# A change to a kernel

A Trainium2 kernel in raw Bass. Each change is traced through the code before it is run; then its result is given, and at the end why.

## The inputs

From the reference program:

~~~python
D_MODEL = 1024
BATCH = 1
SEQ = 512
DEPTH = 2
D_MLSTM = D_MODEL
N_MLSTM_HEADS = 4
MLSTM_HEAD_DIM = D_MLSTM // N_MLSTM_HEADS
D_CONV = D_MODEL
N_CONV_GROUPS = 8
D_MIX = D_MLSTM + D_CONV
D_IN_PROJ = 2 * D_MLSTM + 2 * D_CONV
MLSTM_CONV_K = 4
CONFORMER_CONV_K = 31
CHUNK = 128
D_FF = 4 * D_MODEL
N_ADA = 6
EPS = 1e-6
DEPTH_2 = 1
GRID_W = 64
CTX_LEN = 256
CONV_W = 1024
CONV_K = 3
N_HEADS = 16
HEAD_DIM = 64
ATTN_W = N_HEADS * HEAD_DIM
WIN_ROWS_MAX = 8
WIN_COLS = 16
ROPE_BASE = 10000.0
N_BRANCH = 2
IN_SIZES = [CONV_W] * 4 + [ATTN_W] * 4 + [D_MODEL] * N_BRANCH
IN_COLS = sum(IN_SIZES)
K_OFF = 4 * CONV_W + ATTN_W
V_END = 4 * CONV_W + 3 * ATTN_W
_drawn_inputs = setup_inputs
def setup_inputs(seed=0):
    out = dict(first_inputs(seed))
    for name, value in second_inputs(seed + 1).items():
        if name != "x":
            out[name + "_2"] = value
    return out
def setup_inputs(seed=0):
    import zlib
    import numpy as np
    out = dict(_drawn_inputs(seed))
    spreads = {}
    factors = {'b_conv_m': 4.333,
     'g_mh': 3.238,
     'b_dw': 3.922,
     'b_cn': 7.292,
     'conv_b_2': 8.0,
     'rpb_2': 8.0}
    for name, (base, spread) in spreads.items():
        noise = np.random.default_rng([zlib.crc32(name.encode()), seed]).standard_normal(out[name].shape)
        drawn = base * np.exp(spread * noise) if base else spread * noise
        out[name] = __import__('jax').numpy.asarray(drawn.astype(out[name].dtype))
    for name, factor in factors.items():
        out[name] = (out[name] * factor).astype(out[name].dtype)
    return out
~~~

## The kernel

This version passes the check below. Parts that the changes do not touch are left out, as marked.

~~~python
from collections import deque
from contextlib import ExitStack
import numpy as np
import concourse.bass as bass
from concourse import mybir
F32 = mybir.dt.float32
BF16 = mybir.dt.bfloat16
F32R = mybir.dt.float32r
ALU = mybir.AluOpType
ACT = mybir.ActivationFunctionType
AX = mybir.AxisListType
P = 128
# ... lines 13 to 15 left out
DEPTH = 2
HEADS, HEAD_D = 4, 256
CONV_M, CONV_G = 4, 31
# ... lines 19 to 23 left out
ROWS = T // GRID
# ... lines 25 to 27 left out
CH_COLS = P // ROWS
N_CH = T // P
K_COLS = 32
K_START = [0, 8, 24, 32]
TOEP = 48
RPB_W = 64
# ... lines 34 to 36 left out
RAW, HL, PIECE = 4, 2, 1024
# ... lines 38 to 53 left out
    def mark(self, *key):
        self.count += self.step
        assert self.place.setdefault(key, self.count) == self.count, key
        return self.sem
    def at(self, *key):
        return self.sem, self.place.get(key, 0)
# ... lines 60 to 64 left out
    def wait_ge(self, sem, value):
        if isinstance(self.e, Dry):
            return
        assert value > 0, sem.name
        if self.seen.get(sem.name, 0) < value:
            self.seen[sem.name] = value
            self.engine.wait_ge(sem, value)
# ... lines 72 to 77 stand in the diff
def weight_plan(A):
    plan = []
    def gemm_blocks(key, w, row0, kt, col0, groups, between=(), first=0):
        between = deque(between)
        for g in range(groups):
            for kh in range(kt // 4):
                row = row0 + 512 * ((kh + first) % (kt // 4))
                plan.append(block((key, g, kh), w[row:row + 512, col0 + g * 512:col0 + g * 512 + 512], True))
                if between:
                    plan.append(between.popleft())
        plan.extend(between)
        plan[:] = [b for b in plan if b]
    def gemv_blocks(key, w, g0, g1):
# ... lines 91 to 97 stand in the diff
        for pair in range(4):
            for kh in range(2):
                plan.append(two_ranges((f"glu{l}{pair}", 0, kh),
                                       [w_in[512 * kh:512 * kh + 512, col + 256 * pair:col + 256 * pair + 256]
                                        for col in (GLU_B, GLU_A)]))
                plan.extend(some(1, rest))
        for half in range(2):
            gemm_blocks(f"x_m{l}{half}", w_in, 0, DT, X_M + 512 * half, 1, some(2, rest))
            gemm_blocks(f"z{l}{half}", w_in, 0, DT, Z + 512 * half, 1, some(2, rest))
            for h in (2 * half, 2 * half + 1):
                wq, wk, wv = (A[w][l, h].rearrange("(k p) n -> p k n", p=P) for w in ("w_q", "w_k", "w_v"))
# ... lines 109 to 117 stand in the diff
            q = int(step[-1])
            if step[:2] == "up":
                gemm_blocks(f"{step}_{l}", A["w_ff1"][l], 0, DT, q * 1024, 2, some(4, follow))
            else:
                gemm_blocks(f"{step}_{l}", A["w_ff2"][l], q * 1024, DT, 0, 2, some(4, follow))
    w2 = A["w_in_2"][0]
    for key, col in (("q2", 4096), ("k2", 5120), ("v2", 6144), ("g_b", 9216), ("z_b", 7168)):
        gemm_blocks(key, w2, 0, DT, col, 2)
    gemm_blocks("w_out_attn", A["w_out_attn_2"][0], 0, DT, 0, 2)
    for half in range(2):
        for key, col in (("z_a", 3072), ("b_gate", 0), ("c_gate", 1024), ("x_in", 2048)):
# ... lines 129 to 175 left out
def build(nc, A, out):
    ctx = ExitStack()
    with ctx:
        signals = []
        def signal(name, step=1):
            signals.append(Signal(ctx.enter_context(nc.semaphore(name)), step))
            return signals[-1]
        base = (nc.sbuf_base + 63) // 64 * 64
        n_arena = (nc.sbuf_usable_end - base) // 32 * 32
        ctx.enter_context(nc.sbuf_tensor("arena", [P, n_arena // 4 - 16], F32))
        def at(name, slot, shape, dtype=F32, part=0):
            return nc.alloc_sbuf_tensor_at(name, shape, dtype, offset=base + int(slot * SLOT) + 4 * part)
# ... lines 188 to 190 left out
        raw = [at(f"w_raw{i}", 2 * i, [P, PIECE]) for i in range(RAW)]
# ... lines 192 to 201 left out
        ones = at("ones", 103, [P, P], part=128)
# ... lines 203 to 214 left out
        mod2, mod2c = column(24), column(16)
        s_mix, s_mlp, g_mixo, g_mlpo = ([column(8) for _ in range(DEPTH)] for _ in range(4))
        s_2, s_2c, g_2o = column(8), column(8), column(8)
        cact = column(56)
        stage = at("param_rows", 90, [P, 9, P])
        x_tok = at("x_tok", 80, [P, N_CH, D])
        gemv_row = [at(f"gemv_row{i}", 101 + i, [P, T]) for i in range(2)]
# ... lines 222 to 299 left out
        w_landed = [signal(f"w_landed{i}", 16) for i in range(RAW)]
        first_landed = {blk: signal("w_first_landed{}{}".format(*blk), 16) for blk in w_first}
        first_done = signal("w_first_products")
        raw_free = [ctx.enter_context(nc.semaphore(f"raw_free{i}")) for i in range(RAW)]
        full = signal("bank_full")
        consts, rot_ready = signal("constants"), signal("rotation_ready")
        params_ready, cact_ready = signal("params_ready"), signal("cact_ready")
# ... lines 307 to 312 stand in the diff
        h_tmp, h_hi_ready, h_ready = signal("h_scaled"), signal("h_hi_ready"), signal("h_ready")
        glu_gate, conv_in, pad_ready = signal("glu_gate"), signal("conv_in"), signal("pad_ready")
        tap, tap_product, pool_tap = signal("vector_tap"), signal("tap_product"), signal("pool_tap")
        xm_hi_ready, xm_f, xm_lo_ready = signal("xm_hi_ready"), signal("xm_f"), signal("xm_lo_ready")
        conv4_first = signal("conv4_first_tap")
# ... lines 318 to 353 left out
        plan = weight_plan(A)
        piece_no, n_pieces, slot_of, n_split = {}, 0, {}, 0
        for key, pieces, is_split in plan:
# ... lines 357 to 361 left out
        split_keys = [key for key, _, is_split in plan if is_split]
        split_by_vector = [(key, 0, 1) for key in (*(f"up0_{l}" for l in range(DEPTH)), "glu10", "q2")]
        read_by = {}
        class Banks:
            def __init__(self):
                self.free, self.open, self.ends, self.of, self.before = list(range(8)), {}, [None] * 8, {}, {}
            def take(self, key, drained):
                i = self.free.pop(0)
                if self.ends[i] is not None:
                    before, which = self.ends[i]
# ... lines 372 to 379 stand in the diff
                self.ends[i] = drained
                self.free.append(i)
            def release(self, key):
                self.free.append(self.open.pop(key))
            def close(self, key):
                self.release(key)
                return full.mark(*key)
        class Feed:
            def __init__(self, make):
                self.make, self.next, self.ready, self.pieces = make, 0, set(), 0
            def step(self):
                key, pieces, is_split = plan[self.next]
# ... lines 392 to 423 left out
        class Gemv:
            targets = {"ada0": [(mod[0], 48)], "ada1": [(mod[1], 48)], "mod2": [(mod2, 24), (mod2c, 16)]}
            def __init__(self):
                self.waiting = []
            def goals(self, name, g):
                return [dst for dst, n in self.targets[name] if 4 * g < n]
            def drained(self, name, g):
                return mod_ready, (name, len(self.goals(name, g)) - 1, g)
            def take(self):
                while self.waiting:
                    yield self.waiting.pop(0)
        class Taps:
            def __init__(self, taps, do):
                self.taps, self.do, self.n, self.limit = taps, do, 0, 0
            def run(self, n):
                for _ in range(min(n, self.limit - self.n)):
                    self.do(*self.taps[self.n])
                    self.n += 1
        banks = Banks()
# ... lines 443 to 445 left out
            return (ssum, sq_ring[1], sq_ring[0])[n % 3]
        def half_of(bank, s):
            if s is None:
                return banks.of[bank][:, :], full.at(*bank)
            n = bank[-1]
# ... lines 451 to 458 stand in the diff
                    ps = banks.of[bank] if kh else banks.take(bank, gemv.drained(name, g))
                    c0 = 8 if name == "mod2" else 0
                    pe.wait_ge(*cact_ready.at())
                    pe.wait_ge(*consts.at("cact_pad"))
                    for n in range(2):
                        pe.wait_ge(*w_landed[(p + n) % RAW].at(p + n))
                    for n in range(2):
                        s = (p + n) % RAW
                        for k in range(2):
                            j = 2 * n + k
                            m = pe.e.matmul(ps[32 * j:32 * j + 32, :], cact[:, c0 + 4 * kh + j:c0 + 4 * kh + j + 32],
                                            raw[s][:, 512 * k:512 * k + 512], start=kh == 0, stop=kh == 1)
                        m.then_inc(raw_free[s], 1)
                    if kh:
                        gemv_rows.waiting.append((name, g))
            def first_products(g):
                bank = ("gemv", "ada0", g)
                ps = banks.take(bank, gemv.drained("ada0", g))
                pe.wait_ge(*cact_ready.at())
                pe.wait_ge(*consts.at("cact_pad"))
                for kh in range(2):
                    pe.wait_ge(*first_landed[g, kh].at())
                    for j in range(4):
                        m = pe.e.matmul(ps[32 * j:32 * j + 32, :], cact[:, 4 * kh + j:4 * kh + j + 32],
                                        w_first[g, kh][:, j, :], start=kh == 0, stop=kh == 1)
                m.then_inc(first_done.mark(g), 1)
# ... lines 485 to 490 stand in the diff
                pe.wait_ge(*consts.at("gemv_sel"))
                for n in range(4):
                    m = pe.e.matmul(banks.of[bank][:, w * n:w * n + w], gemv_row[g % 2][:, n * P:(n + 1) * P],
# ... lines 494 to 500 stand in the diff
                for n in range(len(plan_pieces[key])) if pieces is None else pieces:
                    p = piece_no[key] + n
                    pe.wait_ge(raw_free[p % RAW], p // RAW + 1)
            plan_pieces = {key: pieces for key, pieces, _ in plan}
            def three(ps, t, c0, hi, lo, first, last):
                pe.e.matmul(ps, w_lo[t][:, c0:c0 + P], hi, start=first, stop=False, skip_group_check=True)
                pe.e.matmul(ps, w_hi[t][:, c0:c0 + P], lo, start=False, stop=False, skip_group_check=True)
                return pe.e.matmul(ps, w_hi[t][:, c0:c0 + P], hi, start=False, stop=last, skip_group_check=True)
            def gemm_steps(key, group, kt, rhs, bank, drained, ctx_rhs=None, ctx_bank=None, ctx_drained=None,
                           late=False):
                tiles = [4 * group + m for m in range(4)]
                ps = [None if late else banks.take(bank(n), drained(n)) for n in tiles]
# ... lines 513 to 515 left out
                for kh in range(n_kh):
# ... lines 517 to 521 left out
                    for ks in [range(4)] if whole else [range(2), range(2, 4)]:
                        block_ready(blk, range(2) if whole else [ks[0] // 2])
                        for m in range(4):
                            for k in ks:
                                yield
                                if ps[m] is None:
                                    ps[m] = banks.take(bank(tiles[m]), drained(tiles[m]))
# ... lines 529 to 564 left out
            def columns_of_params(which, tiles):
                ps = banks.take(("params", which), (params_ready, (which,)))
                pe.wait_ge(*params_landed.at())
                pe.wait_ge(*consts.at("ident"))
                for n, t in enumerate(tiles):
                    m = pe.e.transpose(ps[:, n * P:(n + 1) * P], stage[:, t, :], ident[:, :])
                m.then_inc(banks.close(("params", which)), 1)
            def mean_square(c):
                ps = banks.take(("mean_square", c), (rstd_ln, (c, 1)))
                pe.wait_ge(*consts.at("ones"))
# ... lines 575 to 582 left out
                m.then_inc(banks.close(("mean_square", c)), 1)
                feed.prefetch()
            def finish_square(c):
                ps = banks.take(("sum_square", c), (rstd_ln, (c, "post", 1)))
                pe.wait_ge(*sq_added.at(c, "post", DT - 1, 1))
                pe.e.matmul(ps[:, :], ones[:, :], ssum[:, :], start=True, stop=True).then_inc(
                    banks.close(("sum_square", c)), 1)
            def finish_half(c, s):
# ... lines 591 to 597 left out
                pe.e.matmul(ps[:, HALF[s]], ones[:, :], sq_ring[1][:, HALF[s]], start=False, stop=True).then_inc(
# ... lines 599 to 616 left out
            def last_group(last, beside_b):
                key, kt, rhs, bank, drained = last
                n_kh = kt // 4
                def take_pairs(s):
                    return [banks.take((*bank(n), s), drained(n + 1, s)) for n in (4, 6)]
# ... lines 622 to 633 left out
                for j in range(2):
# ... lines 635 to 637 left out
                    for two in range(2):
                        block_ready(blk, [two])
                        for m in range(4):
# ... lines 641 to 643 left out
                            if j and two and m % 2:
                                mm.then_inc(banks.close((*bank(4 + m - 1), 0)), 1)
                if pair[1] is None:
                    pair[1] = take_pairs(1)
                for j in range(2):
                    kh = n_kh - 2 + j
                    blk = (key, 1, kh)
                    for m in range(4):
# ... lines 652 to 656 left out
                        if j and m % 2:
                            mm.then_inc(banks.close((*bank(4 + m - 1), 1)), 1)
# ... lines 659 to 663 left out
            def seam(c, last, c2, first, beside=None):
# ... lines 665 to 668 left out
                key, rhs, bank, drained = first
                ps = [banks.take(bank(m), drained(m)) for m in range(4)]
# ... lines 671 to 692 left out
                for m in range(4):
# ... lines 694 to 697 left out
                    mm.then_inc(banks.close(bank(m)), 1)
# ... lines 699 to 702 left out
            def head(l, hd, step):
# ... lines 704 to 707 left out
                if step == 0:
                    for jj in range(2):
# ... lines 710 to 715 left out
                        mt.then_inc(banks.close(("v_t", l, hd, jj)), 1)
# ... lines 717 to 735 left out
                elif step == 3:
# ... lines 737 to 739 left out
                    for i in range(N_CH):
# ... lines 741 to 745 left out
                        m.then_inc(banks.close(("hv", l, hd, i)), 1)
                elif step == 4:
                    for m in range(2):
# ... lines 749 to 752 left out
                        mt.then_inc(banks.close(("h_t", l, hd, m)), 1)
            def conv_norm(l, i, step):
                if step == 0:
                    ps = banks.take(("cn_mean", l, i), (cn_mid, (l, i)))
                    pe.wait_ge(*((pool_tap if i == 7 else tap).at(l, i, CONV_G - 1)))
                    pe.e.matmul(ps[:, :], ones[:, :], conv_acc[i][:, :], start=True, stop=True).then_inc(
                        banks.close(("cn_mean", l, i)), 1)
                elif step == 1:
                    ps = banks.take(("cn_var", l, i), (cn_ln, (l, i)))
                    pe.wait_ge(*cn_sq.at(l, i))
                    pe.e.matmul(ps[:, :], ones[:, :], a_sq[i % 2][:, :], start=True, stop=True).then_inc(
                        banks.close(("cn_var", l, i)), 1)
# ... lines 765 to 768 left out
            def rope_bank(key, n):
                ps = banks.take(("rot", key, n), (rope_sin, (key, n)))
                pe.wait_ge(*rope_raw.at(key, n))
                pe.wait_ge(*rot_ready.at())
                pe.e.matmul(ps[:, :], rot[:, :], raw_t[n % 3][:, :], start=True, stop=True).then_inc(
                    banks.close(("rot", key, n)), 1)
            def layer(l):
# ... lines 776 to 782 stand in the diff
                    gemm(f"x_m{l}{half}", 0, DT, h, lambda n: ("x_m", l, 4 * half + n),
                         lambda n: (conv4_first, (l, 4 * half + n)))
                    gemm(f"z{l}{half}", 0, DT, h, lambda n: ("z", l, 4 * half + n),
                         lambda n: (z_gate, (l, 4 * half + n)))
                    for hd in (2 * half, 2 * half + 1):
# ... lines 788 to 791 left out
                        for s in (2, 0, 1):
                            for m in range(2):
# ... lines 794 to 802 left out
                                mm.then_inc(banks.close(bank), 1)
# ... lines 804 to 812 left out
                mm.then_inc(banks.close(bank), 1)
# ... lines 814 to 819 left out
                pe.wait_ge(*consts.at("gate_sel"))
# ... lines 821 to 831 left out
                m.then_inc(banks.close(("c_col", l)), 1)
# ... lines 833 to 836 left out
                m.then_inc(banks.close(("em_col", l)), 1)
# ... lines 838 to 843 left out
                for what, *which in order:
                    if what == "head":
                        head(l, *which)
                    elif what == "norm":
                        conv_norm(l, *which)
                    elif what == "out":
                        for _ in range(which[0]):
                            next(steps)
                for _ in steps:
                    pass
                c = f"mlp{l}"
                h = h_tile(c)
                seam(f"mix{l}", (f"w_out{l}", 2 * DT, mixed, lambda n: ("w_out", l, n),
                                 lambda n, s: (y_copied, (f"mix{l}", n, s))),
# ... lines 858 to 863 stand in the diff
                        if step[:2] == "up":
                            gemm(f"{step}_{l}", g, DT, h, lambda n: ("up", l, q, n), lambda n: (f_ready, (l, q, n)))
                        else:
                            gemm(f"{step}_{l}", g, DT, f_tile(q), lambda n: ("down", l, q, n),
                                 lambda n: (y_copied, (c, n, 1)) if q == 0 else (y_added, (c, q, n, 1)))
                last = (f"down3_{l}", DT, f_tile(3), lambda n: ("down", l, 3, n),
                        lambda n, s: (y_added, (c, 3, n, s)))
                if l < DEPTH - 1:
                    seam(c, last, f"mix{l + 1}", (f"glu{l + 1}0", h_tile(f"mix{l + 1}"), glu_bank(l + 1, 0),
# ... lines 873 to 876 left out
            def attention_scores(u):
# ... lines 878 to 885 left out
                for t, part in enumerate(PAIR):
                    pe.e.matmul(ps[t][:, NB:], q2[e2][part, i * P:(i + 1) * P], kc[part, e2, :], start=True,
                                stop=True).then_inc(banks.close(("scores2", u, t)), 1)
            def attention_turn(u):
                for t in range(2):
# ... lines 891 to 895 left out
                    m.then_inc(banks.close(("turn", u, t)), 1)
            def attention_values(u):
# ... lines 898 to 908 left out
                if i == N_CH - 1:
                    m.then_inc(banks.close(bank), 1)
                else:
                    m.then_inc(attn_read.mark(u), 1)
            def tile_steps(key, group, rhs, bank, drained):
                feed.both(key, group)
                blocks = [(key, group, kh) for kh in range(2)]
                for part in GATE_PARTS[group]:
                    tiles = [4 * group + m for m in part]
                    ps = [banks.take(bank(n), drained(n)) for n in tiles]
                    for kh, blk in enumerate(blocks):
                        block_ready(blk)
                        for i, m in enumerate(part):
                            for k in range(4):
# ... lines 923 to 929 left out
                                if kh == 1 and k == 3:
                                    read_by[blk, 0] = read_by[blk, 1] = full, bank(tiles[i])
                                    mm.then_inc(banks.close(bank(tiles[i])), 1)
                                yield
                feed.prefetch()
            def out_bank(j):
                for half in range(2):
# ... lines 937 to 941 left out
                    m.then_inc(banks.close(("out", j, half)), 1)
            def second():
# ... lines 944 to 955 left out
                def context(n):
                    if n < DT:
# ... lines 958 to 961 left out
                        m.then_inc(banks.close(("ctx_t", n)), 1)
                    elif 12 <= n < 12 + DT:
# ... lines 964 to 970 left out
                        else:
                            m.then_inc(banks.close(bank), 1)
# ... lines 973 to 977 left out
                def v_bank(n):
                    for half in range(2):
                        ps = banks.take(("v_t2", n, half), (v_ready, (n, half)))
                        pe.wait_ge(*v_copied.at(n, N_CH - 1))
                        for w in range(4):
                            i, rows_half = (4 * half + w) // 2, (4 * half + w) % 2
                            src = v_f[:, i, 4 * rows_half:4 * rows_half + 4, :].rearrange("p r c -> p (r c)")
                            m = pe.e.transpose(ps[:, w * P:(w + 1) * P], src, ident[:, :])
                        m.then_inc(banks.close(("v_t2", n, half)), 1)
                def vc_bank(u2):
# ... lines 988 to 994 left out
                    m.then_inc(banks.close(("vc_t", u2)), 1)
# ... lines 996 to 1026 left out
                for half in range(2):
                    for key, drained in (("z_a", za_silu), ("b_gate", za_gated), ("c_gate", cg_ready),
                                         ("x_in", u_ready)):
                        gemm(f"{key}{half}", 0, DT, h, lambda n: (key, 4 * half + n),
                             lambda n: (drained, (4 * half + n,)))
# ... lines 1032 to 1048 left out
            for f in range(DT):
# ... lines 1050 to 1053 left out
                m.then_inc(banks.close(("x_t", f)), 1)
# ... lines 1055 to 1065 left out
        def scalar_program():
            def feed_piece(key, n, piece, is_split, p):
                s = p % RAW
                if is_split:
                    t = slot_of[key]
                    size = sum(part[1] or PIECE // 2 for part in piece)
                    place = slice(PIECE * n, PIECE * n + size)
                    act.wait_ge(*w_landed[s].at(p))
                    b = split_keys.index(key)
                    if b >= HL:
# ... lines 1076 to 1082 stand in the diff
                for name, g, p in gemv.take():
                    act.wait_ge(raw_free[p % RAW], p // RAW + 1)
                    row_copy(name, g)
            def row_copy(name, g):
                if len(copied) >= 2:
                    act.wait_ge(*full.at("gemv", *copied[-2]))
                copied.append((name, g))
                act.e.activation(gemv_row[g % 2][:, :], banks.of["gemv", name, g][:, :], ACT.Copy).then_inc(
# ... lines 1091 to 1113 left out
            def finish_rstd(key, bank, dst, s=None):
                act.wait_ge(*(full.at(*bank) if s is None else full.at(*bank, s)))
                act.wait_ge(*consts.at("eps"))
                ps, cut = banks.of[bank], HALF[s] if s is not None else slice(0, dst.shape[1])
                dst = ps[:, cut] if dst is None else dst
                act.e.activation(dst, ps[:, cut], ACT.Ln, bias=eps_col, scale=1.0 / D).then_inc(rstd_ln.mark(*key), 1)
                act.wait_ge(*rstd_ln.at(*key))
                act.e.activation(dst, dst, ACT.Exp, scale=-0.5).then_inc(rstd_ready.mark(*key), 1)
            def mean_square(c):
                act.e.preload_act_table_set(LN_EXP)
                for n in range(DT):
# ... lines 1125 to 1132 left out
                    dst = ssum if n == 0 else sq_ring[n % 2]
                    act.e.activation(dst[:, :], x[n], ACT.Square).then_inc(squared.mark(c, n, 1), 1)
# ... lines 1135 to 1234 left out
            def conv_norm(l, i, step):
                p, acc, r = par[l], conv_acc[i][:, :], i % 2
                if step == 0:
                    act.wait_ge(*cn_mid.at(l, i))
                    act.wait_ge(*full.at("gates", l))
                    act.e.activation(a_sq[r][:, :], acc, ACT.Square).then_inc(cn_sq.mark(l, i), 1)
# ... lines 1241 to 1250 left out
                else:
                    act.wait_ge(*cn_scaled.at(l, i))
                    act.e.activation(acc, acc, ACT.Silu, bias=p[:, B_CN + i:B_CN + i + 1]).then_inc(
# ... lines 1254 to 1257 left out
            def layer(l):
# ... lines 1259 to 1268 left out
                def pool_product(i, k):
                    w = p[:, W_DW + 8 * k + i:W_DW + 8 * k + i + 1]
                    src = a_pad[i][:, k:k + T]
# ... lines 1272 to 1295 left out
                waiting = []
# ... lines 1297 to 1312 left out
                def silu_xc(keep):
                    while len(waiting) > keep:
                        n = waiting.pop(0)
                        j = n % 4
                        acc = acc4[j][:, :]
# ... lines 1318 to 1450 left out
            def second():
# ... lines 1452 to 1571 left out
                waiting = []
                def cv_hi(keep):
                    while len(waiting) > keep:
                        n = waiting.pop(0)
                        act.wait_ge(*conv3.at(n, "gated"))
                        act.e.activation(cv[n][0][:, :], ac[n % 4][:, :], ACT.Copy).then_inc(cv_hi_ready.mark(n), 1)
                for half in range(2):
# ... lines 1579 to 1581 left out
                    gemm(f"x_in{half}", 0, DT, lambda n: waiting.append(4 * half + n), lambda: cv_hi(1))
# ... lines 1583 to 1624 left out
            act.e.activation(cact[:, 0:24], par2[:, 72:96], ACT.Silu).then_inc(cact_ready.mark(), 1)
# ... lines 1626 to 1633 left out
            first_row(1)
            for l in range(DEPTH):
                layer(l)
            second()
        def attn_free(n):
# ... lines 1639 to 1645 stand in the diff
                    w = len(goals)
                    b = par2[:, 4 * g:4 * g + 4] if name == "mod2" else par[int(name[-1])][:, 4 * g:4 * g + 4]
                    dve.wait_ge(*full.at("gemv", name, g))
                    dve.wait_ge(*params_ready.at(1))
                    for a, dst in enumerate(goals):
# ... lines 1651 to 1663 stand in the diff
                        if pump:
# ... lines 1665 to 1671 stand in the diff
                dve.wait_ge(*col_step.latest())
                dve.e.tensor_tensor(dst, dst, g, ALU.mult).then_inc(col_step.mark(name, 1), 1)
            def gate_columns(dst, g, gt, name):
                dve.wait_ge(*mod_ready.latest())
                dve.e.tensor_tensor(dst, gt, g, ALU.mult).then_inc(col_step.mark(name, 2), 1)
            def modulate(c, s, sh, half=None, beside=None, split=None):
# ... lines 1678 to 1686 left out
                for n in range(DT):
# ... lines 1688 to 1690 left out
                    dve.e.scalar_tensor_tensor(mod_tmp[n % 4][:, cut], x[n][:, cut], s[:, n:n + 1], root,
                                               ALU.mult, ALU.mult).then_inc(h_tmp.mark(c, n, i), 1)
# ... lines 1693 to 1703 left out
            def residual(c, tiles, ready, g, old, half=None):
# ... lines 1705 to 1712 left out
                for n in range(DT):
                    dve.wait_ge(*ready(n, 1 if n < 4 else i))
                    dve.e.scalar_tensor_tensor(tiles[n][:, cut], tiles[n][:, cut], g[:, n:n + 1], root, ALU.mult,
                                               ALU.mult).then_inc(res_prod.mark(c, n, i), 1)
# ... lines 1717 to 1719 left out
            def seam(c, last, n_kh, evac, ready, g, old, c2, first, s2, sh):
# ... lines 1721 to 1730 left out
                def split():
                    blk = (first, 0, 1)
                    for n in range(2):
# ... lines 1734 to 1736 left out
                        dve.e.tensor_tensor(w_lo[t][:, place], raw[r][:, :], w_hi[t][:, place].bitcast(F32),
                                            ALU.subtract).then_inc(raw_free[r], 1)
# ... lines 1739 to 1745 left out
            def head(l, hd, step):
# ... lines 1747 to 1749 left out
                if step == 2:
                    for j in range(N_CH):
                        dve.wait_ge(*scores_done.at(l, hd, j))
                        dve.wait_ge(*p_exp.at(l, hd, j))
                        dve.e.scalar_tensor_tensor(pt[j][:, :], head_scores[l, hd][j], float(HEAD_D) ** -0.5,
                                                   pt[j][:, :], ALU.mult, ALU.mult).then_inc(p_done.mark(l, hd, j), 1)
                elif step == 3:
                    def normalise(i):
# ... lines 1758 to 1761 left out
                        dve.e.tensor_scalar(y_t2[r][:, i, :], banks.of["hv", l, hd, i][:, 0:HEAD_D], mv[:, 0:1],
                                            col[:, 2:3], ALU.subtract, ALU.mult).then_inc(y_normed.mark(l, hd, i), 1)
                    for i in range(N_CH):
# ... lines 1765 to 1781 left out
                        dve.e.scalar_tensor_tensor(col[:, 1:2], col[:, 0:1], EPS, col[:, 0:1], ALU.mult,
                                                   ALU.mult).then_inc(hv_step.mark(l, hd, i, "eps"), 1)
# ... lines 1784 to 1788 left out
                elif step == 5:
                    for m in range(2):
# ... lines 1791 to 1793 left out
                        dve.e.scalar_tensor_tensor(hm[m], banks.of["h_t", l, hd, m][:, :], p[:, G_MH + n:G_MH + n + 1],
                                                   sig_z[n][:, :], ALU.mult, ALU.mult).then_inc(
                            hm_gated.mark(l, hd, m), 1)
            def conv_norm(l, i, step):
                p, acc = par[l], conv_acc[i][:, :]
# ... lines 1799 to 1802 left out
                elif step == 1:
                    dve.wait_ge(*cn_rstd.at(l, i))
                    dve.e.scalar_tensor_tensor(acc, acc, p[:, G_CN + i:G_CN + i + 1], a_rstd[i % 2][:, :], ALU.mult,
                                               ALU.mult).then_inc(cn_scaled.mark(l, i), 1)
            def layer(l):
                c, p = f"mix{l}", par[l]
                if l == 0:
                    scale_columns(s_mix[l], p[:, G_PRE_MIX:G_PRE_MIX + 8], mod[l][:, 8:16], c)
                    gemv.waiting += [("ada0", 0), ("ada0", 1)]
# ... lines 1812 to 1814 left out
                def vector_tap(i, k):
                    w = p[:, W_DW + 8 * k + i:W_DW + 8 * k + i + 1]
                    src, acc = a_pad[i][:, k:k + T], banks.of["conv", l, i % 2][:, :]
                    if k == 0:
# ... lines 1819 to 1821 left out
                        elif banks.before["conv", l, i]:
                            before, which = banks.before["conv", l, i]
                            dve.wait_ge(*before.at(*which))
                        m = dve.e.tensor_scalar(acc, src, w, p[:, B_DW + i:B_DW + i + 1], ALU.mult, ALU.add)
                    else:
                        dve.wait_ge(*tap.at(l, i, k - 1))
                        last = k == CONV_G - 1
# ... lines 1829 to 1833 left out
                def glu_a(n):
# ... lines 1835 to 1837 left out
                    dve.e.tensor_tensor(a_pad[n][:, CONV_G - 1:], banks.of["glu_a", l, n][:, :], sig_b[n % 4][:, :],
                                        ALU.mult).then_inc(conv_in.mark(l, n), 1)
# ... lines 1840 to 1847 left out
                def x_m(n):
                    xf, acc = x_f[n % 3][:, :], acc4[n % 4][:, :]
# ... lines 1850 to 1994 left out
            def second():
# ... lines 1996 to 2093 left out
                waiting = []
# ... lines 2095 to 2173 left out
        def pool_program():
# ... lines 2175 to 2227 left out
            def layer(l):
# ... lines 2229 to 2241 left out
                waiting = []
# ... lines 2243 to 2302 left out
            def second():
# ... lines 2304 to 2326 left out
                def make_bias(e2, v):
                    for t in range(2):
# ... lines 2329 to 2334 left out
                        src = toep[t][:, ::-1, end - K_COLS + 1:end + 1][:, :, ::-1]
# ... lines 2336 to 2399 left out
        def sync_program():
            issued = [0]
            every = [piece for _, pieces, _ in plan for piece in pieces]
            def issue(limit):
                while issued[0] < min(limit, len(every)):
# ... lines 2405 to 2409 left out
                    for n, (off, size, src) in enumerate(parts):
                        if size is None:
                            dst = raw[s][:, :].rearrange("p (k n) -> p k n", k=2)[:, :, off:off + 256]
                        else:
                            dst = raw[s][:, off:off + size].rearrange("p (k n) -> p k n", k=src.shape[1])
# ... lines 2415 to 2423 left out
            def load_toeplitz(hd):
# ... lines 2425 to 2428 left out
                for qr in range(ROWS):
                    src = bass.AP(t.tensor, (hd * (2 * ROWS - 1) + qr) * RPB_W, [[1, CH_COLS], [RPB_W, ROWS], [1, TOEP]])
# ... lines 2431 to 2530 left out
def param_rows(v):
    rows = np.zeros((9 * P, P), np.float32)
# ... lines 2533 to 2558 left out
def kernel(**inputs):
# ... lines 2560 to 2569 left out
    A = {name: nc.dram_tensor(f"in_{name}", a.shape, mybir.dt.from_np(a.dtype), kind="ExternalInput").ap()
# ... lines 2571 to 2575 left out
~~~

## The check

Each version is built for the chip and then run in the instruction-level simulator with its race detector on. The run must end, and the outputs must be finite and agree with the reference within bounds. A version can fail by a data race, a semaphore race, a deadlock, NaN or inf, wrong values, a read of memory that it has not written, or a refusal by the build. The simulator fills memory that was never written with NaN and refuses most reads of bytes that still belong to an earlier tile.

## Change 1, to the kernel above

~~~diff
--- before.py
+++ after.py
@@ -72,6 +72,8 @@
 def block(key, src, is_split):
     src = src.rearrange("(k p) n -> p k n", p=P)
     return key, [[(0, PIECE, src[:, k:k + 2, :])] for k in (0, 2)], is_split
+def by_vector(name, g):
+    return name == "ada1" or name == "ada0" and g >= 10
 def two_ranges(key, srcs):
     parts = [(256 * i, src.rearrange("(k p) n -> p k n", p=P)) for i, src in enumerate(srcs)]
     return key, [[(col, None, src[:, k:k + 2, :]) for col, src in parts] for k in (0, 2)], True
@@ -91,7 +93,7 @@
         return [block((key, g, kh), w[kh * 512:kh * 512 + 512, g * 512:g * 512 + 512], False)
                 for g in range(g0, g1) for kh in range(2)]
     for l in range(DEPTH):
-        rest = deque(gemv_blocks("ada0", A["w_ada"][0], 4, 12) if l == 0 else [])
+        rest = deque(gemv_blocks("ada0", A["w_ada"][0], 4, 10) if l == 0 else [])
         def some(n, of):
             return [of.popleft() for _ in range(min(n, len(of)))]
         w_in = A["w_in"][l]
@@ -109,9 +111,10 @@
                 plan.append(((f"qkv{l}", h, 0), [[(0, 512, wq), (512, 512, wk)], [(0, 512, wv)]], True))
         gemm_blocks(f"w_out{l}", A["w_out"][l], 0, 2 * DT, 0, 2, first=2)
         if l == 0:
-            follow = gemv_blocks("ada1", A["w_ada"][1], 0, 12)
+            follow = gemv_blocks("ada0", A["w_ada"][0], 10, 12) + gemv_blocks("ada1", A["w_ada"][1], 0, 11)
         else:
-            follow = [b for gemv in gemv_blocks("mod2", A["w_mod_2"][0], 0, 6) for b in (gemv, None)]
+            follow = gemv_blocks("ada1", A["w_ada"][1], 11, 12)
+            follow += [b for gemv in gemv_blocks("mod2", A["w_mod_2"][0], 0, 6) for b in (gemv, None)]
         follow = deque(follow)
         follow.extendleft([None] * 2)
         for step in MLP_ORDER:
@@ -307,6 +310,7 @@
         x_even, x_odd, x_new = signal("x_even"), signal("x_odd"), signal("x_new")
         block_read, w_hi_ready = signal("block_read"), signal("w_hi_ready")
         row_copied, mod_ready = signal("gemv_row_copied"), signal("mod_ready")
+        gemv_step = signal("gemv_step")
         squared, sq_added, sq_read = signal("squared"), signal("square_added"), signal("square_read")
         rstd_ln, rstd_ready = signal("rstd_ln"), signal("rstd_ready")
         col_step, res_prod = signal("column_step"), signal("residual_product")
@@ -372,8 +376,8 @@
                     pe.wait_ge(*before.at(*which))
                 self.ends[i], self.open[key], self.of[key] = drained, i, psum[i]
                 return psum[i]
-            def hold(self, key, i):
-                self.free.remove(i)
+            def hold(self, key):
+                i = self.free.pop(0)
                 self.open[key], self.of[key], self.before[key] = i, psum[i], self.ends[i]
             def give_back(self, key, drained):
                 i = self.open.pop(key)
@@ -451,8 +455,10 @@
             pair = (*bank[:-1], n - n % 2, s)
             return banks.of[pair][:, HALF[n % 2]], full.at(*pair)
         order = mixer_order()
+        parts_of = [[(key[0], key[1]) for key, _, is_split in plan if not is_split and key[2] == 1 and by_vector(*key[:2])
+                     and (key[:2] == ("ada1", 11)) == bool(l)] for l in range(DEPTH)]
         def tensor_program():
-            gemv, gemv_rows = Gemv(), Gemv()
+            gemv, gemv_rows, made, due = Gemv(), Gemv(), Gemv(), Gemv()
             def gemv_products():
                 for name, g, kh, p in gemv.take():
                     bank = ("gemv", name, g)
@@ -485,6 +491,22 @@
             def gemv_columns():
                 for name, g in gemv_rows.take():
                     row_columns(name, g)
+                for name, g in due.take():
+                    made_columns(name, g)
+                due.waiting += made.take()
+            def made_columns(name, g):
+                bank = ("gemv", name, g)
+                ps = banks.take(bank, gemv.drained(name, g))
+                p = piece_no[name, g, 1] + 1
+                pe.wait_ge(raw_free[p % RAW], p // RAW + 1)
+                pe.wait_ge(*consts.at("ones"))
+                for n in range(4):
+                    m = pe.e.matmul(ps[:, n:n + 1], gemv_row[g % 2][:, n * P:(n + 1) * P], ones[:, 0:1], start=True,
+                                    stop=True)
+                m.then_inc(banks.close(bank), 1)
+                for l in range(DEPTH):
+                    if (name, g) == parts_of[l][-1]:
+                        banks.give_back(("gemv_sum", l), gemv.drained(name, g))
             def row_columns(name, g):
                 bank, w = ("gemv", name, g), len(gemv.goals(name, g))
                 pe.wait_ge(*row_copied.at(name, g))
@@ -494,7 +516,12 @@
                                     gemv_sel[:, 0:w], start=True, stop=True)
                 m.then_inc(banks.close(bank), 1)
             def feed_piece(key, n, piece, is_split, p):
-                if not is_split and n == 0:
+                if is_split:
+                    return
+                if by_vector(*key[:2]):
+                    if key[2] == 1 and n == 1:
+                        made.waiting.append(key[:2])
+                elif n == 0:
                     gemv.waiting.append((*key, p))
             feed = Feed(feed_piece)
             def block_ready(key, pieces=None):
@@ -776,7 +803,7 @@
                 c = f"mix{l}"
                 h = h_tile(c)
                 for u in range(2):
-                    banks.hold(("conv", l, u), 6 + u)
+                    banks.hold(("conv", l, u))
                 for pair in range(1 if l else 0, 4):
                     gemm(f"glu{l}{pair}", 0, DT, h, glu_bank(l, pair), glu_drained(l, pair))
                 for half in range(2):
@@ -858,6 +885,7 @@
                      c, (f"up0_{l}", h, lambda n: ("up", l, 0, n), lambda n: (f_ready, (l, 0, n))))
                 def f_tile(q):
                     return lambda k: (f1[q % 2][k][0][:, :], f1[q % 2][k][1][:, :], f_ready.at(l, q, k))
+                banks.hold(("gemv_sum", l))
                 for step in MLP_ORDER:
                     q = int(step[-1])
                     for g in range(1 if step == "up0" else 0, 1 if step == "down3" else 2):
@@ -1076,7 +1104,7 @@
                         before, which = read_by[split_keys[b - HL], n]
                         act.wait_ge(*before.at(*which))
                     act.e.activation(w_hi[t][:, place], raw[s][:, 0:size], ACT.Copy).then_inc(w_hi_ready.mark(p), 1)
-                elif key[2] == 1 and n == 1:
+                elif key[2] == 1 and n == 1 and not by_vector(*key[:2]):
                     gemv.waiting.append((*key[:2], p))
             gemv, copied = Gemv(), []
             def gemv_copy():
@@ -1639,7 +1667,46 @@
             e2, i = work[n]
             return full.at("attn", e2) if i == N_CH - 1 else attn_read.at(n)
         def vector_program():
-            gemv = Gemv()
+            gemv, products, made, due = Gemv(), Gemv(), Gemv(), Gemv()
+            rows = []
+            def gemv_products():
+                for name, g, kh, p in products.take():
+                    l = 0 if (name, g) in parts_of[0] else 1
+                    acc = banks.of["gemv_sum", l][:, :]
+                    for n in range(4):
+                        r, i = (p + n // 2) % RAW, 4 * kh + n
+                        src = raw[r][:, 512 * (n % 2):512 * (n % 2) + 512]
+                        dve.wait_ge(*w_landed[r].at(p + n // 2))
+                        if n % 2:
+                            dve.wait_ge(*gemv_step.at(name, g, i - 1))
+                        elif i:
+                            last = p if n else piece_no[name, g, 0] + 1
+                            dve.wait_ge(raw_free[last % RAW], last // RAW + 1)
+                        dst = acc
+                        if i == 0 and (name, g) == parts_of[l][0]:
+                            before, which = banks.before["gemv_sum", l]
+                            dve.wait_ge(*before.at(*which))
+                        elif i == 0:
+                            last = piece_no[(*rows[-1], 1)] + 1
+                            dve.wait_ge(raw_free[last % RAW], last // RAW + 1)
+                        if i == 7:
+                            if len(rows) >= 2:
+                                dve.wait_ge(*full.at("gemv", *rows[-2]))
+                            rows.append((name, g))
+                            made.waiting.append((name, g))
+                            dst = gemv_row[g % 2][:, :]
+                        if i:
+                            m = dve.e.scalar_tensor_tensor(dst, src, cact[:, i:i + 1], acc, ALU.mult, ALU.add)
+                        else:
+                            m = dve.e.tensor_scalar(dst, src, cact[:, 0:1], None, ALU.mult)
+                        if n % 2:
+                            m.then_inc(raw_free[r], 1)
+                        else:
+                            m.then_inc(gemv_step.mark(name, g, i), 1)
+            def late_add():
+                gemv.waiting += due.take()
+                gemv_add()
+                due.waiting += made.take()
             def gemv_add():
                 for name, g in gemv.take():
                     goals = gemv.goals(name, g)
@@ -1651,13 +1718,19 @@
                         dve.e.tensor_tensor(dst[:, 4 * g:4 * g + 4], banks.of["gemv", name, g][:, a:4 * w:w], b,
                                             ALU.add).then_inc(mod_ready.mark(name, a, g), 1)
             def feed_piece(key, n, piece, is_split, p):
-                if not is_split and key[2] == 1 and n == 1:
+                if is_split:
+                    return
+                if by_vector(*key[:2]):
+                    if n == 0:
+                        products.waiting.append((*key, p))
+                elif key[2] == 1 and n == 1:
                     gemv.waiting.append(key[:2])
             feed = Feed(feed_piece)
             def gemm(key, group, kt, evac=None, pump=None):
                 n_kh = kt // 4
                 for kh in range(n_kh):
                     feed.need((key, group, kh))
+                    gemv_products()
                     for m in range(4):
                         if kh == n_kh - 1 and m and evac:
                             evac(4 * group + m - 1)
@@ -1665,7 +1738,7 @@
                             pump(kh)
                 if evac:
                     evac(4 * group + 3)
-                gemv_add()
+                late_add()
             def scale_columns(dst, g, sc, name):
                 dve.wait_ge(*mod_ready.latest())
                 dve.e.tensor_scalar(dst, sc, 1.0, None, ALU.add).then_inc(col_step.mark(name, 0), 1)
~~~

### Trace

1. Hunks in order.
 - `by_vector` marks ada0 g 10 and 11 and all of ada1.
 - `rest` shrinks to ada0 4..9. `follow` for layer 0 becomes ada0 10, 11 and ada1 0..10. Layer 1 gets ada1 11, then mod2.
 - New semaphore `gemv_step`.
 - `hold` pops the oldest free bank in place of 6+u, and the conv holds follow.
 - `parts_of` is shared; `made`, `due` and `made_columns` go on TensorE.
 - PE `feed_piece` skips vector blocks.
 - PSUM bank `("gemv_sum", l)` is held after the seam into the MLP.
 - ScalarE no longer copies these rows.
 - VectorE gains `gemv_products` (raw, cact, the sum bank, `gemv_row`), `late_add` and a new `feed_piece`.

2. Plan lengths. `rest` has 6 groups x 2 = 12 blocks; the glu loop takes 8, and x_m and z of half 0 take 2 + 2, so all leave. Layer 0 `follow` has 4 + 22 + 2 None = 28; eight MLP steps take 4 each, 32. Layer 1 has 2 + 24 + 2 = 28. No block is lost.

3. Arithmetic. Row block i = 4*kh + n sits in raw slot (p + n//2) % 4, half n % 2, and is scaled by `cact[:, i:i + 1]`. That matches the old `cact[:, 4 * kh + j...]` with c0 = 0. After i = 7, `gemv_row` holds 128 partial sums per column, and the product with `ones[:, 0:1]` sums partitions and turns 128 columns into one. `ps[:, 0:4]` fits `a:4 * w:w` with w = 1. The values agree.

4. Do the accumulator steps rely on VectorE queue order? The Trainium skill's Vector page says a same-engine read after write needs a semaphore. i = 1 waits `gemv_step` of i = 0. i = 2 (n = 2) waits raw_free of piece p, incremented by i = 1. i = 4 waits `piece_no[name, g, 0] + 1`, incremented by i = 3. i = 5 and 7 wait steps 4 and 6. Row 2's i = 0 waits the previous row's last raw_free, which comes from its i = 7, the last reader of the sum. Every link has a wait.

5. raw_free counts. Each piece still gets one increment: odd n on VectorE in place of the PE's `m.then_inc(raw_free[s], 1)`. The even n read is finished first, because odd n waits `gemv_step`. Value p//4 + 1 on a slot is reached only by piece p, as the slot is reloaded only afterwards. No second increment can meet it.

6. PE read of `gemv_row`. `made_columns` waits raw_free for `piece_no[name, g, 1] + 1`, which is i = 7's increment. Then `full` is marked by `banks.close(bank)`. The bank's drain is `mod_ready, (name, 0, g)`, marked by `gemv_add` for a = 0. Correct key.

7. Reuse of `gemv_row`. Row order is ada0 10, 11, ada1 0..11, with parity 0,1,0,1 throughout. From the third row, i = 7 waits `full` of `rows[-2]`. In `gemv_row` the first two rows follow those of ada0 8 and 9, whose `full` VectorE already awaited in `gemv_add` during the mixer. In layer 1 ScalarE writes row 1 for mod2 1, last used by ada1 11. ScalarE waits raw_free of mod2 1's products, which PE issues two steps after ada1 11 is fed; `made_columns` lies between if `gemv_columns` runs about once per gemm, and the PE page gives in-order matmul completion. The exact call sites are left out.

8. Operands. `scalar_tensor_tensor` takes raw from SBUF and acc from PSUM: one PSUM tensor input, fp32 output, all starting at partition 0. `tensor_scalar(..., None, ALU.mult)` has the form of `scale_columns`. The matmul is fp32 with 128 x 128 stationary and N = 1; each of the four is a closed group, so clearing bits in the bank harms nothing. Legal.

9. Does cact reach VectorE ordered? No direct wait is added, but VectorE waited `full` of earlier ada0 groups, whose PE products waited `cact_ready`. Ordered by that chain.

10. The held bank. `banks.before["gemv_sum", l]` is unpacked without a None test. By the first MLP the FIFO list has been through all banks many times, so an end exists. The first row of each `parts_of[l]` waits it. `give_back` ends it with mod_ready of ada1 10 or ada1 11, which follows i = 7 by way of PE and VectorE. Nobody else touches the bank meanwhile.

11. Can banks run out? ada1 10 uses follow items 26 and 27, step 6, so its columns may slip into layer 1. There two conv, one sum, four gemm tiles and one gemv bank would make 8, exactly the supply. Seam takes are partly left out; the printed ones close their pair banks as they go.

12. Deadlock by ring depth? One row is made per gemm. VectorE finishes row j at the start of a gemm and waits for columns of row j-2. PE makes those one `gemv_columns` call after feeding, thus by about the end of the previous gemm, whose tiles VectorE has already evacuated. In layer 0's MLP each product block after the first takes the raw slots of the product block before it, which VectorE's own earlier products free. `late_add` waits one gemm later, after its own evacuations. No cycle appears.

13. Conv holds. The tap code tests `elif banks.before["conv", l, i]` and waits it, so any popped bank is handled. The oldest bank's drain precedes the first taps.

14. Readers of moved columns. ada0 10, 11 fill mod[0][:, 40:48], by the mixer's 8:16 scale layout the MLP gate. The scale and shift of the MLP (24:40) still come from g 6..9 in the mixer. ada0 11 is added by step 2, ada1 11 by step 1 of layer 1. Is `gate_columns` for the MLP called after that? Its call lines are left out; it waits only `mod_ready.latest()`. The split at exactly 10 fits a call near the end of the MLP, but no printed line closes it. Layer 1's mix columns, ada1 0..5, are added well before the layer 0 seam.

15. Weighing. Printed hazards close. The riskiest new access is PE's read of `gemv_row`, closed by `pe.wait_ge(raw_free[p % RAW], p // RAW + 1)`. What remains is the unprinted place of the MLP gate read and the bank peak in the seam; neither is shown to fail. Forecast: a pass.

Verdict before the run: it passes the check (chance of passing: 71 in 100).

### Result

The version passed the check. It also gave the right result on a Trainium2 chip.

## Why change 1 passed

A near version failed with a data race:

~~~text
RaceCondition: Single-core race (core 0)
WRITE(bank3) without proper synchronization with prior op READ(bank3) which is DVE instruction #587, but this WRITE is only synchronized with DVE instructions through #586.
[cut]
~~~

From that version to this one:

~~~diff
--- before.py
+++ after.py
@@ -1687,4 +1687,7 @@
                             before, which = banks.before["gemv_sum", l]
                             dve.wait_ge(*before.at(*which))
+                        elif i == 0:
+                            last = piece_no[(*rows[-1], 1)] + 1
+                            dve.wait_ge(raw_free[last % RAW], last // RAW + 1)
                         if i == 7:
                             if len(rows) >= 2:
~~~

The likeliest place to break is the seam between two rows that share one PSUM bank, `acc = banks.of["gemv_sum", l][:, :]`. At i = 7 a row reads `acc` and writes `gemv_row`; at i = 0 the next row overwrites `acc` with `tensor_scalar`. Both are VectorE instructions, and what the second would otherwise lack is a wait on the first.

The kept line is `elif i == 0: last = piece_no[(*rows[-1], 1)] + 1` with `dve.wait_ge(raw_free[last % RAW], last // RAW + 1)`. Piece `piece_no[..., 1] + 1` gets its increment from the previous row's i = 7, so the wait covers exactly that read.

The near version lacks only these three lines. Its message says a WRITE to bank3 follows a READ by DVE #587 while synchronized only through #586: likely #587 is i = 7 and #586 is i = 6, on which i = 7 itself waited through `gemv_step`.

The rule comes from the message: a VectorE write needs a wait that covers VectorE's own earlier read of the same bytes, or an explicit drain. The Trainium skill's Vector engine page measures only same-engine read-after-write, so whether this write-after-read does harm on a chip is not run. The passing version ran correctly on a chip.

The trace in hindsight. Step 4 decided it: "Row 2's i = 0 waits the previous row's last raw_free, which comes from its i = 7", the very link the near version omits. 

Recounted: 12 blocks in `rest`, 28 entries in each layer's `follow`, and `ada1` 10 at items 26 and 27. Steps 7, 11 and 14 rest partly on left-out call sites, and step 12 on unprinted evacuation order. The pass settles, for this build and simulator, the bank peak of step 11, the deadlock of step 12 and the gate read of step 14. Step 15 named the `gemv_row` read as riskiest; the near run points to the sum bank's reuse instead.

To carry over. When VectorE accumulates successive rows in one held PSUM bank, check that the first write of each new row waits on the previous row's last read of that bank, as well as that each step waits on the one before it inside a row.
